# A change to a kernel

A Trainium2 kernel in raw Bass. Each change is traced through the code before it is run; then its result is given, and at the end why.

## The inputs

From the reference program:

~~~python
D_MODEL = 1024
BATCH = 1
SEQ = 256
DEPTH = 2
CTX_LEN = 256
GRID_W = 64
N_EVEN = (DEPTH + 1) // 2
N_ODD = DEPTH // 2
EPS = 1e-6
MLA_HEADS = 8
QK_NOPE = 64
QK_ROPE = 32
QK_HEAD = QK_NOPE + QK_ROPE
V_HEAD = 64
Q_LORA = 384
KV_LORA = 256
ROPE_BASE = 10000.0
Q_BLOCK = 128
FNET_GROUPS = 4
FNET_GROUP_W = 128
FNET_W = FNET_GROUPS * FNET_GROUP_W
CONF_GROUPS = 4
CONF_W = 512
CONF_WIDTH = 31
SC_W = 512
SC_WIDTH = 3
D_FF = -(-8 * D_MODEL // (3 * 256)) * 256
EVEN_KV_END = Q_LORA + KV_LORA + QK_ROPE
EVEN_IN = EVEN_KV_END + FNET_W
EVEN_MIX = MLA_HEADS * V_HEAD + FNET_W
ODD_IN = 2 * CONF_W + 3 * SC_W
ODD_MIX = CONF_W + SC_W
DEPTH_2 = 1
N_MIXERS = 2
N_MOD = 6
NORM_EPS = 1e-6
NA_HEADS = 16
NA_HEAD_DIM = D_MODEL // NA_HEADS
NA_WIN_H = 8
NA_WIN_W = 16
HY_FILTER_WIDTH = 64
HY_EMB_DIM = 33
HY_BANDS = (HY_EMB_DIM - 1) // 2
HY_SHORT_WIDTH = 3
HY_DECAY_TARGET = 1e-2
HY_SHORT_DECAY_PCT = 0.3
HY_LONG_DECAY_PCT = 1.5
D_FF_2 = 2816
FFN_CONV_WIDTH = 3
def setup_inputs(seed=0):
    out = dict(first_inputs(seed))
    for name, value in second_inputs(seed + 1).items():
        if name != "x":
            out[name + "_2"] = value
    return out
def setup_inputs(seed=0):
    import zlib
    import numpy as np
    out = dict(_drawn_inputs(seed))
    spreads = {}
    factors = {'ctx': 4.611,
     'a_q_ln_g': 8.0,
     'a_kv_ln_g': 8.0,
     'a_w_uq': 2.678,
     'a_w_uk': 2.957,
     'a_q_norm_g': 8.0,
     'a_k_norm_g': 8.0,
     'b_conf_dw_b': 8.0,
     'b_conf_ln_g': 7.388,
     'b_conf_ln_b': 8.0,
     'l0_norm1_2': 8.0,
     'l0_na_q_gain_2': 8.0,
     'l0_na_k_gain_2': 8.0,
     'l0_na_rpb_2': 8.0,
     'l0_ffn_conv_b_2': 31.669,
     'l0_norm2_2': 8.0}
    for name, (base, spread) in spreads.items():
        noise = np.random.default_rng([zlib.crc32(name.encode()), seed]).standard_normal(out[name].shape)
        drawn = base * np.exp(spread * noise) if base else spread * noise
        out[name] = jnp.asarray(drawn.astype(out[name].dtype))
    for name, factor in factors.items():
        out[name] = (out[name] * factor).astype(out[name].dtype)
    return out
~~~

## The kernel

This version passes the check below. Parts that the changes do not touch are left out, as marked.

~~~python
import math
from contextlib import ExitStack
import numpy as np
import concourse.bass as bass
from concourse import mybir
P = 128
D = 1024
KT = D // P
T = 256
F_FF = 2816
FT = F_FF // P
EPS = 1e-6
# ... lines 13 to 16 left out
CONF_K, SC_K, CG = 31, 3, 4
NA_H, NA_D, GRID_W, WIN = 16, 64, 64, 16
ROWS = T // GRID_W
TOEP = 2 * GRID_W - 1
DRS = 2 * ROWS - 1
MASKED = -1e30
BLK = KT * P
RING = 6
# ... lines 25 to 27 left out
POOL_CONV = (0, 2)
TAP_RING = 8
BIASES = 4
# ... lines 31 to 34 left out
W_IN1, N_IN1 = W_FF0 + 3 * FT, 20
W_OUT1 = W_IN1 + N_IN1
W_FF1 = W_OUT1 + KT
# ... lines 38 to 50 left out
def row_place(g):
    return ROW_GROUPS.index(g)
# ... lines 53 to 56 left out
def ada_issue_table():
    at = {RING + n: 17 + n for n in range(4)}
    at.update({14: 21, 17: 23, 18: 25, 19: 28, 20: 30, 21: 37, 22: 38, 23: 39, 24: 40, 25: 44, 35: 48})
    for w0, sums, first, cap in ((W_FF0, FF0_SUMS, 44, 96), (W_FF1, FF1_SUMS, 104, 132)):
        for i, n in enumerate(sums):
            m = first + AGRP + sum(sums[:i])
            if n:
                at[w0 + 13 + 6 * i] = min(cap, m + 2 * (n > 1))
# ... lines 65 to 79 stand in the diff
        out[name] = (at, at + n)
        at += n
    return out, at
PARAMS, N_PARAMS = columns([
    ("c", LAYERS * KT * 2), ("ada_b", LAYERS * MODS), ("norm1", LAYERS * KT), ("norm2", LAYERS * KT),
    ("q_ln", QL_T), ("kv_ln", KVL_T), ("q_norm", 1), ("k_norm", 1), ("k_nope", 1),
    ("conf_dw", CG * CONF_K), ("conf_b", CG), ("ln_g", CG), ("ln_b", CG), ("sc_dw", CG * SC_K),
# ... lines 87 to 91 left out
STATS, N_STAT = columns(
    [(("norm", n), 2) for n in range(8)] + [("kv", 4), ("ql", 2), ("mq", 2 * MLA_H), ("mk", 4 * MLA_H), (("conf", 0), CG), (("conf", 1), CG)]
    + [(("qk", j), 8 if j < 8 else 4) for j in range(16)])
SQ_ORDER = (0, 1, 5, 2, 3, 4, 6, 7)
# ... lines 96 to 98 left out
def constant_table():
# ... lines 100 to 125 left out
    both = np.stack([np.cos(w) * norm, -np.sin(w) * norm])
# ... lines 127 to 129 left out
    first = np.clip(q - WIN // 2, 0, GRID_W - WIN)[:, None]
    put("mask", np.where((k >= first) & (k < first + WIN), 0.0, MASKED))
    return t
def program(nc, weights, ada, xt_in, ctx1_in, ctx2_in, params_in, consts_in, rpb_in, out_t):
    fp, fr = mybir.dt.float32, mybir.dt.float32r
    ALU, ACT, AX = mybir.AluOpType, mybir.ActivationFunctionType, mybir.AxisListType
    MUL, ADD, SUB = ALU.mult, ALU.add, ALU.subtract
    ctx = ExitStack()
    with ctx:
        def sb(name, shape, dt=fp):
            return ctx.enter_context(nc.sbuf_tensor(name, shape, dt))
        def sem(name):
            return ctx.enter_context(nc.semaphore(name))
# ... lines 143 to 147 left out
        h_hi = sb("h_hi", [P, KT, 2 * T], fr)
        h_lo = sb("h_lo", [P, KT, 2 * T], fr)
# ... lines 150 to 178 left out
        bank = [ctx.enter_context(nc.psum_tensor(f"bank{i}", [P, 2 * T], fp)) for i in range(8)]
        def pc(name, j=0, n=1):
            c0, _ = PARAMS[name]
            return par[:, c0 + j:c0 + j + n]
# ... lines 183 to 199 left out
        confp = vals[:, 0:2, :].rearrange("p a b -> p (a b)")[:, 0:CG * 288].rearrange("p (g t) -> p g t", g=CG)
        cacc = vals[:, 2, :].rearrange("p (g t) -> p g t", g=CG)
        ccen = vals[:, 3, :].rearrange("p (g t) -> p g t", g=CG)
        tap = work[:, 1536:1536 + TAP_RING * T].rearrange("p (b t) -> p b t", b=TAP_RING)
# ... lines 204 to 206 left out
        bias = sb("bias", [P, BIASES, GRID_W, DRS])
# ... lines 208 to 211 left out
        s_par, s_con, s_x, s_ctx = sem("params_loaded"), sem("selectors_loaded"), sem("x_loaded"), sem("ctx_loaded")
        s_tab = sem("tables_loaded")
        w_loaded = [sem(f"w_loaded{i}") for i in range(RING)]
        a_loaded = [sem(f"a_loaded{i}") for i in range(AGRP)]
        hi_done, split_done, w_used = sem("w_hi_done"), sem("w_split_done"), sem("w_used")
        a_used = sem("ada_block_used")
        full = [sem(f"bank{i}_full") for i in range(8)]
        cs_ready, mod_ready, gain_ready = sem("cond_ready"), sem("mods_ready"), sem("gain_ready")
        const_ready, pads_ready = sem("const_ready"), sem("pads_ready")
        added, pool_taps = sem("squares_added"), sem("pool_taps")
        taps_made, rope_placed = sem("tap_products"), sem("rope_placed")
        ctx_sq = sem("context_sq")
        sq_ready, root_ready, inv_ready = sem("norm_sq"), sem("root_ready"), sem("root_inverted")
        ada_copied, ada_turned, ada_cleared = sem("ada_copied"), sem("ada_turned"), sem("ada_cleared")
        cond_copied = sem("cond_row_copied")
        ada_summed, sum_mods = sem("ada_block_summed"), sem("summed_mods_ready")
        krsq_ready, kr_taken, rope_ready = sem("rope_sq"), sem("rope_taken"), sem("rope_ready")
        tmp_ready, hhi_ready, hlo_ready = sem("norm_scaled"), sem("h_hi_ready"), sem("h_lo_ready")
        x_updated = sem("x_updated")
        lat_ready, lsq_ready, ltmp_ready = sem("latents_ready"), sem("latent_sq"), sem("latent_scaled")
        lhi_ready, llo_ready = sem("latent_hi"), sem("latent_lo")
        f1_ready, o_hi, o_lo = sem("dft1_ready"), sem("mix_hi"), sem("mix_lo")
        v_ready = sem("values_ready")
        usq_ready, unit_ready, head_ready = sem("unit_sq"), sem("unit_gained"), sem("head_ready")
        nmax_ready, exp_ready, rinv_ready, pT_ready, pv_done, o_copied, o_normed = (
            sem("nmax_ready"), sem("exp_ready"), sem("row_sums_inverted"), sem("probT_ready"), sem("pv_done"),
# ... lines 238 to 244 stand in the diff
        ff_act, ff_mul, ff_hi, ff_lo = sem("ff_activated"), sem("ff_product"), sem("ff_hi"), sem("ff_lo")
        ff_pad, ff_cv = sem("ff_padded"), sem("ff_convolved")
        dve_seq, act_seq = sem("dve_step"), sem("act_step")
        stored = sem("stored")
        acc_done = sem("down_bank_done")
        tiles, last_taken, made_count = {}, [None] * 8, [0] * 8
        def place_tile(name, b, taken, made=None):
            if made is None:
                made_count[b] += 1
                made = (full[b], made_count[b])
            tiles[name] = (b, made, last_taken[b])
# ... lines 256 to 263 left out
        def place_rows(g):
            n = row_place(g)
            place_tile(("rows", g), 2 if n in (1, 3) else 6, (ada_copied, n + 1), (a_used, AGRP * (n + 1)))
            place_tile(("columns", g), (3, 4)[n % 2] if n < 4 else 6, (mod_ready, n + 1), (ada_turned, n + 1))
# ... lines 268 to 296 left out
                place_tile((name, "tr", n), 2 + n % 2, (pT_ready, at0 + n + 1))
            for p in range(heads // 2):
                place_tile((name, "o", p), 4 + p % 2, (o_normed, at0 // 4 + p + 1))
        def place_ffn(layer):
            if layer == 0:
# ... lines 302 to 307 stand in the diff
            place_norm((2, 4, 7)[layer])
            if layer < 2:
                place_rows((24, 27)[layer])
            if layer == 1:
                place_tile(("inv", 5), 6, (tmp_ready, KT * 6))
            for b in range(4):
                place_tile(("acc", layer, b), b, (x_updated, KT * (2 * layer + 1) + 2 * b + 2),
                           used((W_FF0, W_FF1, W_FF2)[layer] + 3 * FT - 1))
            for s in range(2):
                place_tile(("up", layer, s), 4 + s, (ff_mul, FT * (layer + 1) + s + 1), used(-1))
        place_attention("mla", MLA_H, 0, 4)
# ... lines 319 to 325 stand in the diff
                     else (sg_ready, g + 1) if j < 8 else (scc_ready, g - 3))
            place_tile(("in1", j), j % 4, taken, used(W_IN1 + j))
        place_cond(1, 4)
        for half in range(2):
            place_tile(("csum", half), 4, (cen_ready, half + 1))
            place_stat(("conf", half), 5)
            place_tile(("inv", "conf", half), 5, (cn_ready, half + 1))
# ... lines 333 to 338 left out
        for half in range(2):
# ... lines 340 to 351 left out
        def wait_tile(eng, name):
            b, made, _ = tiles[name]
            eng.wait_ge(*made)
# ... lines 355 to 359 left out
        def wait_mods(eng, groups):
            eng.wait_ge(mod_ready, rows_before(groups))
            if sums_before(groups):
                eng.wait_ge(sum_mods, sums_before(groups))
        NORMS = [("x", T, 0, 0, 0), ("c", 0, 1, 0, 0), ("x", T, 0, 0, 1), ("x", T, 0, 1, 0),
                 ("x", T, 0, 1, 1), ("c", 0, 1, 2, 0), ("x", T, 0, 2, 0), ("x", T, 0, 2, 1)]
        UPDATES = [0, 0, 1, 2, 3, 4, 4, 5]
# ... lines 367 to 376 left out
        def _(sp):
# ... lines 378 to 382 left out
            def ada_to(n):
                while ada_next[0] < n:
                    m = ada_next[0]
                    s, old = m % AGRP, STREAM[m // AGRP - 1] if m >= AGRP else -1
                    if old in ROW_GROUPS:
                        sp.wait_ge(a_used, AGRP * row_place(old) + s + 1)
# ... lines 389 to 413 left out
        def _(pool):
            nc.gpsimd.memset(eps[:], EPS).then_inc(const_ready, 1)
            nc.gpsimd.memset(eps_q[:], QK * EPS).then_inc(const_ready, 1)
            def load_bias(h):
                if h >= BIASES:
                    pool.wait_ge(bias_used, h - (BIASES - 1))
                src = bass.AP(rpb_in.tensor, h * TOEP * DRS + (GRID_W - 1) * DRS,
# ... lines 421 to 423 left out
            def add_squares(n):
                v = sq_of(n)
                for k in range(1, POOLED[n]):
                    pool.wait_ge(*squared(n, k))
                    nc.gpsimd.tensor_tensor(v[:, 0, :], v[:, 0, :], v[:, k, :], ADD).then_inc(added, 1)
# ... lines 429 to 431 left out
            def mask_bias(h):
                pool.wait_ge(b_loaded[h % BIASES], 16 * (h // BIASES + 1))
                nc.gpsimd.tensor_tensor(bias[:, h % BIASES, :, :], bias[:, h % BIASES, :, :],
                                        cc("mask").unsqueeze(2).broadcast_to([P, GRID_W, DRS]), ADD)\
# ... lines 436 to 440 left out
            pool.wait_ge(o_lo, FN_T)
# ... lines 442 to 445 left out
            add_squares(3)
            for m, (g, k) in enumerate(POOL_TAPS):
                if k == 0:
                    continue
# ... lines 450 to 457 stand in the diff
            pool.wait_ge(ada_summed, AGRP * sums_before(24))
            for h in range(BIASES):
                load_bias(h)
            for h in range(BIASES):
# ... lines 462 to 469 left out
        def _(act):
# ... lines 471 to 477 left out
            def split_to(w):
                while hi_next[0] <= min(w, N_W - 1):
                    n = hi_next[0]
                    split_hi(n, n % RING, n // RING + 1)
                    hi_next[0] += 1
# ... lines 483 to 487 left out
            def root(name, width, bias=eps):
                b = wait_tile(act, ("sum", name))
                c0, c1 = STATS[name]
                nc.scalar.activation(stat[:, c0:c1], b[:, 0:c1 - c0], ACT.Sqrt, bias=bias[:], scale=1.0 / width)\
                    .then_inc(root_ready, 1)
            def ada_copy(g):
                b = wait_tile(act, ("rows", g))
                if row_place(g):
                    act.wait_ge(ada_turned, row_place(g))
                nc.scalar.copy(ada_s[:], b[:, :]).then_inc(ada_copied, 1)
# ... lines 498 to 501 left out
            def square(n, k):
                src, upd = NORMS[n][0], UPDATES[n]
# ... lines 504 to 515 left out
            def shift(n, k):
# ... lines 517 to 519 left out
                nc.scalar.activation(h_hi[:, k, c0:c0 + T], tmp[:, k, :], ACT.Identity, bias=sh).then_inc(hhi_ready, 1)
# ... lines 521 to 537 left out
            def exponential(name, at0, query_scale, n):
# ... lines 539 to 542 left out
                nc.scalar.activation(prob[:, n % PROBS, :], b[:, :], ACT.Exp, bias=nmax[:, n:n + 1],
                                     scale=query_scale(n), accum_out=rsum[:, n:n + 1]).then_inc(exp_ready, 1)
            def attention(name, heads, at0, o0, query_scale, w_next, begun=0):
# ... lines 546 to 552 left out
                def out_copied(p):
                    b = wait_tile(act, (name, "o", p))
                    if p >= 2:
                        act.wait_ge(o_lo, o0 + p - 1)
                    nc.scalar.copy(o_unit[:, p % 2, :], b[:, 0:T]).then_inc(o_copied, 1)
                def out_hi(p):
                    act.wait_ge(o_normed, at0 // 4 + p + 1)
                    nc.scalar.copy(h_hi[:, p, 0:T], o_unit[:, p % 2, :]).then_inc(o_hi, 1)
# ... lines 561 to 577 left out
            def ffn(layer):
                w0, g0 = (W_FF0, W_FF1, W_FF2)[layer], FT * layer
                split_to(w0 + LEAD - 1)
                def turn(i, splits_on=True):
# ... lines 582 to 584 left out
                    def activate(s):
# ... lines 586 to 589 left out
                        else:
# ... lines 591 to 593 left out
                            nc.scalar.copy(gpad[:, s, 1:T + 1], bank[b][:, 0:T]).then_inc(ff_pad, 1)
# ... lines 595 to 644 left out
            def latent_square(c0, src):
                nc.scalar.activation(lsq[:, c0:c0 + src.shape[1]], src, ACT.Square).then_inc(lsq_ready, 1)
# ... lines 647 to 687 left out
            def fourier_hi(g):
                b = wait_tile(act, ("dft2", g))
                nc.scalar.copy(h_hi[:, 4 + g, 0:T], b[:, 0:T]).then_inc(o_hi, 1)
# ... lines 691 to 711 left out
            warm(ACT.Sigmoid)
            made = [0]
            def tap_products(n):
                for m in range(made[0], made[0] + n):
                    g, k = POOL_TAPS[m]
# ... lines 717 to 728 stand in the diff
                act.wait_ge(cen_ready, half + 1)
                nc.scalar.activation(csq[:, g:g + 2, :], ccen[:, g:g + 2, :], ACT.Square).then_inc(csq_ready, 1)
            for j in range(N_IN1):
                split_to(W_IN1 + max(j + LEAD, 5))
                if j == 1:
# ... lines 734 to 741 stand in the diff
                        act.wait_ge(conf_ready, j // 2 - 1)
                    nc.scalar.activation(sgate[:, j // 2 % 2, :], b[:, 0:T], ACT.Sigmoid).then_inc(sg_ready, 1)
                elif 8 <= j < 16 and j % 2 == 0:
                    b = wait_tile(act, ("in1", j))
                    g = (j - 8) // 2
                    act.wait_ge(conf_ready, 4 if g < 2 else 4 + g - 1)
                    nc.scalar.copy(sgate[:, g % 2, :], b[:, 0:T]).then_inc(scc_ready, 1)
                elif j >= 16:
# ... lines 750 to 761 stand in the diff
            for half in range(2):
                act.wait_ge(cn_ready, half + 1)
                for g in (2 * half, 2 * half + 1):
                    nc.scalar.activation(cacc[:, g, :], ccen[:, g, :], ACT.Silu, bias=pc("ln_b", g), scale=pc("ln_g", g))\
                        .then_inc(conf_out, 1)
# ... lines 767 to 772 stand in the diff
            for k in range(KT):
                square(6, k)
            norm_root(6)
            norm(6)
            for j in range(17):
                if j < 16:
                    split_to(W_K2 + j + LEAD)
# ... lines 780 to 782 left out
                if j:
                    root(("qk", j - 1), NA_D)
            for half in range(2):
                split_to(W_V2 + 4 * half + 3 + LEAD - 1)
# ... lines 787 to 797 left out
        def _(dve):
            lo_next = [0]
            seq = [0]
            def step(ins):
                seq[0] += 1
                ins.then_inc(dve_seq, 1)
                dve.wait_ge(dve_seq, seq[0])
# ... lines 805 to 808 left out
            def split_to(w):
                while lo_next[0] <= min(w, N_W - 1):
                    n = lo_next[0]
                    split_lo(n, n % RING)
                    lo_next[0] += 1
            def ada_take(g):
                dve.wait_ge(ada_turned, row_place(g) + 1)
                at = PARAMS["ada_b"][0]
                mflat = mods[:].rearrange("p l m c -> p (l m) c")
                dst, b = mflat[:, AGRP * g:AGRP * (g + 1), :], par[:, at + AGRP * g:at + AGRP * (g + 1)]
                bank_of = bank[tiles["columns", g][0]]
                nc.vector.tensor_tensor(dst, bank_of[:, 0:2 * AGRP].rearrange("p (m c) -> p m c", c=2),
                                        b.unsqueeze(2).broadcast_to([P, AGRP, 2]), ADD).then_inc(mod_ready, 1)
            sums_next, bias_next = [0], [0]
            flat_mods = mods[:].rearrange("p l m c -> p (l m) c")
            def add_mod_biases(n):
                while bias_next[0] < n:
# ... lines 826 to 828 left out
                    nc.vector.tensor_tensor(of_group, of_group, pc("ada_b", AGRP * g, AGRP), ADD).then_inc(sum_mods, 1)
                    bias_next[0] += 1
            def sum_mod_blocks(n):
                for m in range(sums_next[0], sums_next[0] + n):
# ... lines 833 to 836 left out
                    dve.wait_ge(a_loaded[s], 16 * STREAM.index(g) + 16)
# ... lines 838 to 843 left out
            def invert(name):
                c0, c1 = STATS[name]
                dve.wait_ge(root_ready, STAT_ORDER.index(name) + 1)
                nc.vector.reciprocal(stat[:, c0:c1], stat[:, c0:c1]).then_inc(inv_ready, 1)
            def norm_gain(n):
                src, c0, col, layer, which = NORMS[n]
# ... lines 850 to 857 left out
                if n == 5:
                    dve.wait_ge(mod_ready, len(ROW_GROUPS))
# ... lines 860 to 864 left out
            def scale(n, k):
                v = ctxT if NORMS[n][0] == "c" else xT
                inv = wait_tile(dve, ("inv", n))
                nc.vector.scalar_tensor_tensor(out=tmp[:, k, :], in0=v[:, k, :], scalar=gain[:, k:k + 1],
                                               in1=inv[:, 0:T], op0=MUL, op1=MUL).then_inc(tmp_ready, 1)
            def shift_low(n, k):
                src, c0, col, layer, which = NORMS[n]
                m0 = 3 * KT * which
                dve.wait_ge(hhi_ready, KT * n + k + 1)
                nc.vector.scalar_tensor_tensor(
                    out=h_lo[:, k, c0:c0 + T], in0=tmp[:, k, :], scalar=mods[:, layer, m0 + k, col:col + 1],
                    in1=h_hi[:, k, c0:c0 + T].bitcast(fp), op0=ADD, op1=SUB).then_inc(hlo_ready, 1)
# ... lines 877 to 911 left out
            def attention(name, heads, at0, o0, w_next):
# ... lines 913 to 915 left out
                def out_normed(p):
                    b = wait_tile(dve, (name, "o", p))
                    dve.wait_ge(o_copied, at0 // 4 + p + 1)
                    nc.vector.tensor_tensor(o_unit[:, p % 2, :], o_unit[:, p % 2, :], b[:, T:2 * T], MUL).then_inc(o_normed, 1)
                def out_lo(p):
                    dve.wait_ge(o_hi, o0 + p + 1)
                    nc.vector.tensor_tensor(h_lo[:, p, 0:T], o_unit[:, p % 2, :], h_hi[:, p, 0:T].bitcast(fp), SUB)\
                        .then_inc(o_lo, 1)
# ... lines 924 to 926 left out
                for j in range(heads):
# ... lines 928 to 932 left out
                    if 1 <= j <= LEAD:
                        split_to(w_next + j - 1)
# ... lines 935 to 940 left out
                out_lo(heads // 2 - 2)
                out_normed(heads // 2 - 1)
                out_lo(heads // 2 - 1)
            def project_out(layer, w0):
# ... lines 945 to 950 stand in the diff
                                                   op0=MUL, op1=ADD).then_inc(x_updated, 1)
                if layer == 0:
                    invert(("norm", 5))
            def ffn(layer):
                w0, g0 = (W_FF0, W_FF1, W_FF2)[layer], FT * layer
                split_to(w0 + LEAD - 1)
                def turn(i, splits_on=True):
# ... lines 958 to 960 left out
                    def convolve(s):
                        at = PARAMS["ff_conv"][0]
                        nc.vector.tensor_copy(taps[:, s, :], par[:, bass.ds(8 * i + (at + 4 * s), 4)])\
                            .then_inc(dve_seq, 1)
                        dve.wait_ge(dve_seq, 2 * i + (seq[0] + s + 1))
# ... lines 966 to 968 left out
                        for m in (1, 2):
                            dve.wait_ge(ff_cv, 6 * i + (3 * s + m))
                            nc.vector.scalar_tensor_tensor(out=cv[:, s, m, :], in0=gpad[:, s, m:m + T],
                                                           scalar=taps[:, s, m:m + 1], in1=cv[:, s, m - 1, :],
                                                           op0=MUL, op1=ADD).then_inc(ff_cv, 1)
# ... lines 974 to 1030 left out
                for j in range(KT):
                    b, made, _ = tiles["acc", layer, j // 2]
                    if j < KT - 2:
                        dve.wait_ge(acc_done, (KT // 2 - 1) * layer + j // 2 + 1)
                    else:
                        dve.wait_ge(*made)
                    nc.vector.scalar_tensor_tensor(out=xT[:, j, :], in0=bank[b][:, (j % 2) * T:(j % 2 + 1) * T],
                                                   scalar=mods[:, layer, 5 * KT + j, 0:1], in1=xT[:, j, :],
                                                   op0=MUL, op1=ADD).then_inc(x_updated, 1)
            nc.vector.memset(bank[6][:, :], 0.0).then_inc(ada_cleared, 1)
            nc.vector.memset(bank[2][:, :], 0.0).then_inc(ada_cleared, 1)
# ... lines 1042 to 1046 left out
            dve.wait_ge(mod_ready, 2)
# ... lines 1048 to 1054 left out
            dve.wait_ge(mod_ready, 4)
# ... lines 1056 to 1066 left out
            def query_lo(k):
                dve.wait_ge(lhi_ready, k + 1)
                nc.vector.tensor_tensor(q_lo[k], tmp[:, 4 + k, :], q_hi[k].bitcast(fp), SUB).then_inc(llo_ready, 1)
            for j in range(N_IN0):
# ... lines 1071 to 1078 left out
                if j == 7:
                    inv = wait_tile(dve, ("inv", "ql"))
                    for k in range(QL_T):
                        nc.vector.scalar_tensor_tensor(out=tmp[:, 4 + k, :], in0=cq[:, k, :], scalar=pc("q_ln", k),
                                                       in1=inv[:, 0:T], op0=MUL, op1=MUL).then_inc(ltmp_ready, 1)
# ... lines 1084 to 1103 left out
            for k in range(KVL_T):
                nc.vector.scalar_tensor_tensor(
                    out=tmp[:, 2 * k:2 * k + 2, :].rearrange("p a t -> p (a t)"), in0=ckv[:, k, :],
                    scalar=pc("kv_ln", k), in1=inv[:, :], op0=MUL, op1=MUL).then_inc(ltmp_ready, 1)
            for k in range(KVL_T):
                dve.wait_ge(lhi_ready, QL_T + k + 1)
                nc.vector.tensor_tensor(h_lo[:, 2 * k:2 * k + 2, T:2 * T], tmp[:, 2 * k:2 * k + 2, :],
                                        h_hi[:, 2 * k:2 * k + 2, T:2 * T].bitcast(fp), SUB).then_inc(llo_ready, 1)
            def fourier_lo(g):
                b = wait_tile(dve, ("dft2", g))
                dve.wait_ge(o_hi, g + 1)
                nc.vector.tensor_tensor(h_lo[:, 4 + g, 0:T], b[:, 0:T], h_hi[:, 4 + g, 0:T].bitcast(fp), SUB)\
                    .then_inc(o_lo, 1)
# ... lines 1117 to 1143 left out
            for h in range(MLA_H):
                inv = wait_tile(dve, ("inv", "mk", h))
                dve.wait_ge(rope_placed, h + 1)
                nc.vector.tensor_tensor(keysT[0:QK, h, :], keysT[0:QK, h, :], inv[0:QK, :], MUL).then_inc(head_ready, 1)
# ... lines 1148 to 1156 left out
            tap_list = [(g, k) for g in range(CG) if g not in POOL_CONV for k in range(CONF_K)]
            taps_done, tap_seq = [0], {}
            def conv_taps(n):
                for g, k in tap_list[taps_done[0]:taps_done[0] + n]:
                    src = confp[:, g, 1 + k:1 + k + T]
                    wk = pc("conf_dw", CONF_K * g + k)
                    acc = bank[7][:, (k % 2) * T:(k % 2 + 1) * T]
                    if k < 2:
                        if g == tap_list[-1][0]:
                            dve.wait_ge(conv_done, 1)
                        ins = nc.vector.tensor_scalar(acc, src, wk, pc("conf_b", g) if k == 0 else 0.0, MUL, ADD)
                    else:
                        dve.wait_ge(dve_seq, tap_seq[k - 2])
                        ins = nc.vector.scalar_tensor_tensor(out=cacc[:, g, :] if k == CONF_K - 2 else acc, in0=src,
                                                             scalar=wk, in1=acc, op0=MUL, op1=ADD)
                    seq[0] += 1
                    tap_seq[k] = seq[0]
                    ins.then_inc(dve_seq, 1)
                    if k == CONF_K - 1:
# ... lines 1176 to 1181 stand in the diff
                dve.wait_ge(conf_ready, 4 + g + 1)
                for k in range(SC_K):
                    src = scp[:, g, k:k + T]
                    wk = pc("sc_dw", SC_K * g + k)
                    if k == 0:
                        ins = nc.vector.tensor_scalar(acc, src, wk, None, MUL)
                    else:
                        dve.wait_ge(dve_seq, tap_seq["short"])
                        ins = nc.vector.scalar_tensor_tensor(out=sacc[:, g, :] if k == SC_K - 1 else acc, in0=src,
                                                             scalar=wk, in1=acc, op0=MUL, op1=ADD)
                    seq[0] += 1
                    tap_seq["short"] = seq[0]
                    ins.then_inc(dve_seq, 1)
                    conv_taps(1)
                dve.wait_ge(dve_seq, tap_seq["short"])
            def centre(half):
                b = wait_tile(dve, ("csum", half))
                g = 2 * half
                nc.vector.scalar_tensor_tensor(
                    out=ccen[:, g:g + 2, :].rearrange("p g t -> p (g t)"), in0=b[:, :], scalar=-1.0 / P,
                    in1=cacc[:, g:g + 2, :].rearrange("p g t -> p (g t)"), op0=MUL, op1=ADD).then_inc(cen_ready, 1)
            def conf_normed(half):
                g = 2 * half
                inv = wait_tile(dve, ("inv", "conf", half))
                cg = ccen[:, g:g + 2, :].rearrange("p g t -> p (g t)")
                nc.vector.tensor_tensor(cg, cg, inv[:, :], MUL).then_inc(cn_ready, 1)
            def short_low(g):
                dve.wait_ge(o_hi, 8 + g + 1)
                nc.vector.tensor_tensor(h_lo[:, 4 + g, 0:T], sacc[:, g, :], h_hi[:, 4 + g, 0:T].bitcast(fp), SUB)\
                    .then_inc(o_lo, 1)
            for pad in (confp[:, :, 0:16], confp[:, :, 16 + T:], scp[:, :, 0:1], scp[:, :, 1 + T:]):
                step(nc.vector.memset(pad, 0.0))
            for j in range(N_IN1):
                split_to(W_IN1 + max(j + LEAD, 5))
                g = j // 2
                if j < 8 and j % 2:
                    b = wait_tile(dve, ("in1", j))
                    dve.wait_ge(sg_ready, g + 1)
                    nc.vector.tensor_tensor(confp[:, g, 16:16 + T], b[:, 0:T], sgate[:, g % 2, :], MUL)\
                        .then_inc(conf_ready, 1)
                    dve.wait_ge(conf_ready, g + 1)
                elif 8 <= j < 16 and j % 2:
# ... lines 1224 to 1226 left out
                    nc.vector.tensor_tensor(scp[:, g, 1:1 + T], b[:, 0:T], sgate[:, g % 2, :], MUL)\
                        .then_inc(conf_ready, 1)
                    short_conv(g)
                elif j >= 16:
                    g = j - 16
                    b = wait_tile(dve, ("in1", j))
# ... lines 1233 to 1261 stand in the diff
            norm(6)
            for j in range(17):
                if j < 16:
                    split_to(W_K2 + j + LEAD)
                    sum_mod_blocks(1)
# ... lines 1267 to 1270 left out
                    nc.vector.tensor_scalar(dst, b[:, 0:n], pc("na_k" if j < 8 else "na_q"), None, MUL)\
                        .then_inc(unit_ready, 1)
                    dve.wait_ge(unit_ready, 8 + j + 1)
                if j:
# ... lines 1275 to 1279 left out
                    nc.vector.scalar_tensor_tensor(out=dst, in0=dst, scalar=1.0 if i < 8 else NA_D ** -0.5,
                                                   in1=inv[:, 0:n], op0=MUL, op1=MUL).then_inc(head_ready, 1)
# ... lines 1282 to 1290 left out
        def _(pe):
# ... lines 1292 to 1299 left out
            def ada_rows(g, ks=range(KT)):
                b = bank[tiles["rows", g][0]]
                if ks[0] == 0:
                    if row_place(g) < 2:
                        pe.wait_ge(ada_cleared, row_place(g) + 1)
                    write_tile(pe, ("rows", g))
                for k in ks:
                    s, part = k // 2, k % 4
                    if k % 2 == 0:
                        pe.wait_ge(a_loaded[s], 16 * STREAM.index(g) + 16)
                    ins = nc.tensor.matmul(b[32 * part:32 * part + 2, :], cs[:, g // (MODS // AGRP), k, :],
                                           a_raw[:, s, (k % 2) * 512:(k % 2 + 1) * 512], start=(k < 4), stop=(k >= 4),
                                           tile_position=(0, 32 * part))
                    if k % 2:
                        ins.then_inc(a_used, 1)
            def ada_columns(g):
                b = write_tile(pe, ("columns", g))
                pe.wait_ge(ada_copied, row_place(g) + 1)
                for m in range(AGRP):
                    ins = nc.tensor.matmul(b[:, 2 * m:2 * m + 2], ada_s[:, m * P:(m + 1) * P], cc("of_cond"),
                                           start=True, stop=True)
                ins.then_inc(ada_turned, 1)
# ... lines 1322 to 1339 left out
            def norm_sums(n):
                b = write_tile(pe, ("sum", ("norm", n)))
                at = SQ_ORDER.index(n)
                ks = [0, *range(POOLED[n], KT)]
                ks = ks[1:] + ks[:1] if POOLED[n] < KT - 1 else ks
                for k in ks:
                    if k:
                        pe.wait_ge(*squared(n, k))
                    else:
                        pe.wait_ge(added, sum(POOLED[m] - 1 for m in SQ_ORDER[:at + 1]))
# ... lines 1350 to 1353 left out
            def norm_spread(n):
                pe.wait_ge(inv_ready, STAT_ORDER.index(("norm", n)) + 1)
# ... lines 1356 to 1366 left out
            def project(name, w, rhs, n, after_norm=None, between={}):
                b = write_tile(pe, name)
                split_ready(w)
                for k in range(KT):
                    if k in between:
                        between[k]()
                    if after_norm is not None:
                        pe.wait_ge(hlo_ready, KT * after_norm + k + 1)
                    a = wtile(w, k * P, P)
                    ins = split3(b[:, 0:n], a[0], a[1], rhs(h_hi, k), rhs(h_lo, k), k == 0, k == KT - 1)
                ins.then_inc(w_used, 1)
            def project_four(names, w, rhs, order, ready, between={}):
                banks = [write_tile(pe, name) for name in names]
                split_ready(w + len(names) - 1)
                for k in order:
                    if k in between:
                        between[k]()
                    pe.wait_ge(*ready(k))
                    for j, b in enumerate(banks):
                        a = wtile(w + j, k * P, P)
                        ins = split3(b[:, 0:T], a[0], a[1], rhs(h_hi, k), rhs(h_lo, k), k == order[0], k == order[-1])
                        if k == order[-1]:
                            ins.then_inc(w_used, 1)
            def both(h, k):
                return h[:, k, :]
            def xs(h, k):
# ... lines 1393 to 1439 left out
                    if j:
                        weigh(j - 1)
                weigh(heads - 1)
            def project_out(layer, w0):
# ... lines 1444 to 1452 stand in the diff
            def ffn(layer):
                w0, g0 = (W_FF0, W_FF1, W_FF2)[layer], FT * layer
                def turn(i):
                    def up(s):
# ... lines 1457 to 1461 left out
                        for e in range(2):
                            w = w0 + 2 * s + e
                            pe.wait_ge(split_done, 6 * i + (w + 1))
                            out = (bank[b][:, e * T:(e + 1) * T] if layer < 2 else bank[b][:, 0:T] if e
                                   else bank[tiles["gate", s][0]][:, 0:T])
                            for k in range(KT):
                                if s == 0 and e == 0:
                                    pe.wait_ge(hlo_ready, KT * (2, 4, 7)[layer] + k + 1)
# ... lines 1470 to 1478 left out
                            write_tile(pe, ("acc", layer, j // 2))
                        b = bank[tiles[("acc", layer, j // 2)][0]]
# ... lines 1481 to 1503 left out
            def first_products(ks):
                for k in ks:
                    pe.wait_ge(hlo_ready, k + 1)
# ... lines 1507 to 1539 left out
            for j in range(2, N_IN0):
# ... lines 1541 to 1550 left out
                if j == 6:
                    pe.wait_ge(inv_ready, STAT_ORDER.index("ql") + 1)
# ... lines 1553 to 1555 left out
            for g in range(FN_T):
# ... lines 1557 to 1561 left out
                if g == 1:
                    pe.wait_ge(inv_ready, STAT_ORDER.index("kv") + 1)
# ... lines 1564 to 1637 left out
            for t in range(4):
                b = write_tile(pe, ("v0", t))
                for k in range(KVL_T):
                    at = (2 * k + t // 2, T + (t % 2) * P)
# ... lines 1642 to 1645 left out
            pe.wait_ge(inv_ready, STAT_ORDER.index("mk") + 1)
# ... lines 1647 to 1651 left out
                if h in (3, 6):
                    pe.wait_ge(head_ready, 2)
                    scores("mla", latent_rows, h // 4)
            attention("mla", MLA_H, 0, latent_rows, lambda h, kt: vals0[:, kt, h * VH:(h + 1) * VH], 4, 2)
            project_out(0, W_OUT0)
# ... lines 1657 to 1663 stand in the diff
                b = write_tile(pe, ("csum", half))
                nc.tensor.matmul(b[:, :], ones.broadcast_to([P, P]),
                                 cacc[:, 2 * half:2 * half + 2, :].rearrange("p g t -> p (g t)"),
                                 start=True, stop=True).then_inc(full_of(("csum", half)), 1)
            def conf_squares(half):
                pe.wait_ge(csq_ready, half + 1)
                sums(("conf", half), [[csq[:, g, t * P:(t + 1) * P]] for g in (2 * half, 2 * half + 1) for t in range(2)],
                     ones)
            def conf_spread(half):
# ... lines 1673 to 1696 stand in the diff
            def key_part(j, c0, ks):
                b = bank[tiles["qk", j][0]]
                if c0 == 0 and ks[0] == 0:
                    write_tile(pe, ("qk", j))
                    split_ready(W_K2 + j)
                    pe.wait_ge(hlo_ready, 6 * KT)
                for k in ks:
                    if c0:
                        pe.wait_ge(hlo_ready, 6 * KT + k + 1)
                    a = wtile(W_K2 + j, k * P, P)
                    ins = split3(b[:, c0:c0 + T], a[0], a[1], h_hi[:, k, c0:c0 + T], h_lo[:, k, c0:c0 + T], k == 0,
# ... lines 1708 to 1715 left out
            def spread_qk(i):
                pe.wait_ge(inv_ready, STAT_ORDER.index(("qk", i)) + 1)
# ... lines 1718 to 1766 left out
    def across(at, m, tiles=None):
# ... lines 1768 to 1791 left out
    across(W_IN1, np.concatenate([woven(gate, a), woven(scc, sx), sb_], axis=1))
# ... lines 1793 to 1861 left out
~~~

## The check

Each version is built for the chip and then run in the instruction-level simulator with its race detector on. The run must end, and the outputs must be finite and agree with the reference within bounds. A version can fail by a data race, a semaphore race, a deadlock, NaN or inf, wrong values, a read of memory that it has not written, or a refusal by the build. The simulator fills memory that was never written with NaN and refuses most reads of bytes that still belong to an earlier tile.

## Change 1, to the kernel above

~~~diff
--- before.py
+++ after.py
@@ -65,15 +65,16 @@
                 at[w0 + 14 + 6 * i] = min(cap, m + n - (n != 2))
                 at[w0 + 16 + 6 * i] = min(cap, m + n)
     at[W_IN1 + 12] = 100
-    at[W_IN1 + 20] = 104
+    at[W_FF1] = 104
     at[W_FF1 + 12] = 108
     for j in range(16):
         at[W_K2 + 4 + RING + j] = min(N_A, 132 + j)
     return at
 ADA_ISSUED = ada_issue_table()
-POOL_TAPS = [(g, k) for g in POOL_CONV for k in range(CONF_K)]
+POOL_K = 26
+POOL_TAPS = [(g, k) for g in POOL_CONV for k in range(POOL_K)]
 def added_to(m):
-    return m - m // CONF_K
+    return POOL_K * (m // POOL_K) + max(1, m % POOL_K)
 def columns(sizes):
     out, at = {}, 0
     for name, n in sizes:
@@ -238,7 +239,7 @@
             sem("heads_copied"), sem("heads_normed"))
         sg_ready, conf_ready, cen_ready, csq_ready = (
             sem("sigmoid_ready"), sem("gated"), sem("centred"), sem("centred_sq"))
-        conv_done = sem("conv_group_done")
+        conv_done, base_ready = sem("conv_group_done"), sem("conv_base_ready")
         cn_ready, conf_out, scc_ready, sc_out = sem("conf_normed"), sem("conf_silu"), sem("scc_ready"), sem("short_out")
         b_loaded = [sem(f"bias_loaded{i}") for i in range(BIASES)]
         bias_ready, bias_used = sem("bias_masked"), sem("bias_used")
@@ -302,6 +303,7 @@
                 place_stat(("norm", 5), 4)
             if layer == 1:
                 last_taken[6] = last_taken[7] = (conv_done, 2)
+                place_rows(26)
             for j in range(KT):
                 place_tile(("out", layer, j), j % 4, (x_updated, 2 * KT * layer + j + 1),
                            used((W_OUT0, W_OUT1, W_OUT2)[layer] + j))
@@ -319,7 +321,6 @@
         place_ffn(0)
         place_norm(3)
         place_rows(25)
-        place_rows(26)
         for j in range(N_IN1):
             g = j // 2
             taken = ((sc_out, j - 15) if j >= 16 else (conf_ready, g + 1) if j % 2
@@ -450,8 +451,12 @@
                 pool.wait_ge(taps_made, m + 1)
                 if k > 1:
                     pool.wait_ge(pool_taps, added_to(m - 1))
-                nc.gpsimd.tensor_tensor(cacc[:, g, :], cacc[:, g, :], tap[:, m % TAP_RING, :], ADD)\
-                    .then_inc(pool_taps, 1)
+                first = tap[:, (m - 1) % TAP_RING, :] if k == 1 else cacc[:, g, :]
+                nc.gpsimd.tensor_tensor(cacc[:, g, :], first, tap[:, m % TAP_RING, :], ADD).then_inc(pool_taps, 1)
+                if k == POOL_K - 1:
+                    pool.wait_ge(pool_taps, added_to(m))
+                    pool.wait_ge(base_ready, POOL_CONV.index(g) + 1)
+                    nc.gpsimd.tensor_tensor(cacc[:, g, :], cacc[:, g, :], ccen[:, g, :], ADD).then_inc(pool_taps, 1)
             add_squares(4)
             add_squares(6)
             pool.wait_ge(s_tab, 16)
@@ -717,12 +722,9 @@
                     src, wk = confp[:, g, 1 + k:1 + k + T], pc("conf_dw", CONF_K * g + k)
                     if k == 0:
                         act.wait_ge(conf_ready, g + 1)
-                        ins = nc.scalar.activation(cacc[:, g, :], src, ACT.Identity, bias=pc("conf_b", g), scale=wk)
-                    else:
-                        if m >= TAP_RING:
-                            act.wait_ge(pool_taps, added_to(m - TAP_RING))
-                        ins = nc.scalar.activation(tap[:, m % TAP_RING, :], src, ACT.Copy, scale=wk)
-                    ins.then_inc(taps_made, 1)
+                    if m >= TAP_RING:
+                        act.wait_ge(pool_taps, added_to(m - TAP_RING))
+                    nc.scalar.activation(tap[:, m % TAP_RING, :], src, ACT.Copy, scale=wk).then_inc(taps_made, 1)
                 made[0] += n
             def centred_square(half):
                 g = 2 * half
@@ -734,8 +736,6 @@
                     ada_copy(25)
                 if j == 4:
                     cond_copy(1)
-                if j == 7:
-                    ada_copy(26)
                 if j < 8 and j % 2 == 0:
                     b = wait_tile(act, ("in1", j))
                     if j >= 4:
@@ -750,12 +750,12 @@
                     g = j - 16
                     act.wait_ge(sc_out, g + 1)
                     nc.scalar.copy(h_hi[:, 4 + g, 0:T], sacc[:, g, :]).then_inc(o_hi, 1)
-                if j == 12:
+                if j == 15:
                     centred_square(0)
-                if j == 13:
-                    root(("conf", 0), P)
                 if j >= 2:
-                    tap_products(min(5, CONF_K * (1 + (j > 6)) - made[0]))
+                    tap_products(max(0, min(5 + 17 * (j - 2) // 6, len(POOL_TAPS)) - made[0]))
+            root(("conf", 0), P)
+            split_to(W_OUT1 + 5)
             centred_square(1)
             root(("conf", 1), P)
             warm(ACT.Silu)
@@ -767,6 +767,7 @@
                 for g in (2 * half, 2 * half + 1):
                     act.wait_ge(conf_out, g + 1)
                     nc.scalar.copy(h_hi[:, g, 0:T], cacc[:, g, :]).then_inc(o_hi, 1)
+            ada_copy(26)
             project_out(W_OUT1, 4)
             ffn(1)
             warm(ACT.Sqrt)
@@ -945,6 +946,8 @@
                 wait_mods(dve, 12 * layer + 6)
                 for j in range(KT):
                     split_to(w0 + max(j + LEAD, 5))
+                    if layer == 1 and j == 6:
+                        ada_take(26)
                     b = wait_tile(dve, ("out", layer, j))
                     nc.vector.scalar_tensor_tensor(out=xT[:, j, :], in0=b[:, 0:T],
                                                    scalar=mods[:, layer, 2 * KT + j, 0:1], in1=xT[:, j, :],
@@ -1176,6 +1179,24 @@
                         dve.wait_ge(dve_seq, tap_seq[k])
                         nc.vector.tensor_tensor(cacc[:, g, :], cacc[:, g, :], acc, ADD).then_inc(conv_done, 1)
                 taps_done[0] = min(len(tap_list), taps_done[0] + n)
+            def conv_base(g):
+                acc = bank[6][:, 0:T]
+                for k in range(POOL_K, CONF_K):
+                    src = confp[:, g, 1 + k:1 + k + T]
+                    wk = pc("conf_dw", CONF_K * g + k)
+                    if k == POOL_K:
+                        ins = nc.vector.tensor_scalar(acc, src, wk, pc("conf_b", g), MUL, ADD)
+                    else:
+                        dve.wait_ge(dve_seq, tap_seq["base"])
+                        ins = nc.vector.scalar_tensor_tensor(out=ccen[:, g, :] if k == CONF_K - 1 else acc, in0=src,
+                                                             scalar=wk, in1=acc, op0=MUL, op1=ADD)
+                    if k == CONF_K - 1:
+                        ins.then_inc(base_ready, 1)
+                    else:
+                        seq[0] += 1
+                        tap_seq["base"] = seq[0]
+                        ins.then_inc(dve_seq, 1)
+                        conv_taps(conv_due)
             def short_conv(g):
                 acc = bank[6][:, (g % 2) * T:(g % 2 + 1) * T]
                 conv_taps(1)
@@ -1233,29 +1254,31 @@
                     nc.vector.tensor_tensor(sacc[:, g, :], b[:, 0:T], sacc[:, g, :], MUL).then_inc(sc_out, 1)
                     if g:
                         short_low(g - 1)
-                if 3 <= j < 16:
-                    conv_taps(max(0, min(5 * (j - 2), CONF_K * (1 + (j >= 7))) - taps_done[0]))
-                if j == 1:
+                if j == 2:
+                    conv_due = 0
+                    conv_base(POOL_CONV[0])
+                if j == 6:
+                    conv_due = 1
+                    conv_base(POOL_CONV[1])
+                if 3 <= j < 19:
+                    conv_taps(max(0, min(4 * (j - 2), CONF_K * (1 + (j >= 7))) - taps_done[0]))
+                if j == 2:
                     ada_take(25)
-                if j == 8:
-                    ada_take(26)
-                if j == 11:
+                if j == 14:
                     centre(0)
-                if j == 13:
-                    invert(("conf", 0))
-                if j == 14:
-                    conf_normed(0)
-                if j == 15:
-                    conv_taps(len(tap_list) - taps_done[0])
-                if j == 19:
-                    centre(1)
+            invert(("conf", 0))
+            split_to(W_OUT1 + 5)
             short_low(CG - 1)
+            centre(1)
+            conf_normed(0)
             invert(("conf", 1))
-            conf_normed(1)
-            for g in range(CG):
-                dve.wait_ge(o_hi, 12 + g + 1)
-                nc.vector.tensor_tensor(h_lo[:, g, 0:T], cacc[:, g, :], h_hi[:, g, 0:T].bitcast(fp), SUB)\
-                    .then_inc(o_lo, 1)
+            for half in range(2):
+                if half:
+                    conf_normed(1)
+                for g in (2 * half, 2 * half + 1):
+                    dve.wait_ge(o_hi, 12 + g + 1)
+                    nc.vector.tensor_tensor(h_lo[:, g, 0:T], cacc[:, g, :], h_hi[:, g, 0:T].bitcast(fp), SUB)\
+                        .then_inc(o_lo, 1)
             project_out(1, W_OUT1)
             norm(4)
             ffn(1)
@@ -1444,9 +1467,16 @@
                 def mixed_ready(k):
                     return (o_lo, 8 * layer + (1 + (k if layer == 2 else (k + 4) % KT)))
                 order = list(range(KT)) if layer == 2 else [4, 5, 6, 7, 0, 1, 2, 3]
-                between = {6: lambda: conf_squares(1), 0: lambda: conf_spread(1)} if layer == 1 else {}
+                def second_half_sums():
+                    conf_squares(1)
+                    ada_rows(26, range(4))
+                    conf_spread(1)
+                between = {5: lambda: conf_sum(1), 7: lambda: conf_spread(0), 0: second_half_sums,
+                           2: lambda: ada_rows(26, range(4, KT))} if layer == 1 else {}
                 project_four([("out", layer, j) for j in range(4)], w0, mixed, order, mixed_ready, between)
                 for j in range(4, KT):
+                    if layer == 1 and j == 6:
+                        ada_columns(26)
                     project(("out", layer, j), w0 + j, mixed, T)
                 if layer == 0:
                     norm_sums(5)
@@ -1657,7 +1687,7 @@
             norm(2, 24)
             ffn(0)
             norm(3, 25)
-            project_four([("in1", j) for j in range(4)], W_IN1, xs, range(KT), lambda k: (hlo_ready, 3 * KT + k + 1))
+            project_four([("in1", j) for j in range(2)], W_IN1, xs, range(KT), lambda k: (hlo_ready, 3 * KT + k + 1))
             def conf_sum(half):
                 pe.wait_ge(conv_done, half + 1)
                 pe.wait_ge(pool_taps, added_to(CONF_K * (half + 1) - 1))
@@ -1673,24 +1703,16 @@
                 pe.wait_ge(inv_ready, STAT_ORDER.index(("conf", half)) + 1)
                 c0 = STATS["conf", half][0]
                 spread(("inv", "conf", half), [column(c0 + t) for t in range(4)])
-            for j in range(3, N_IN1):
-                if j == 3:
+            for j in range(2, N_IN1):
+                project(("in1", j), W_IN1 + j, xs, T)
+                if j == 2:
                     ada_columns(25)
-                if j > 3:
-                    project(("in1", j), W_IN1 + j, xs, T)
                 if j == 4:
                     cond_spread(1)
-                if j == 6:
-                    ada_rows(26)
-                if j == 8:
-                    ada_columns(26)
-                if j == 13:
+                if j == 14:
                     conf_sum(0)
-                if j == 15:
+                if j == 17:
                     conf_squares(0)
-                if j == 16:
-                    conf_spread(0)
-            conf_sum(1)
             project_out(1, W_OUT1)
             norm(4, 27)
             ffn(1)
~~~

### Trace

1. Hunks in order.
   - Issue table: key `W_IN1 + 20` is respelled `W_FF1`. `POOL_K = 26` shortens `POOL_TAPS`, and `added_to` gets a new formula.
   - A new semaphore `base_ready`.
   - `place_rows(26)` moves into the layer-1 branch after `last_taken[6] = last_taken[7] = (conv_done, 2)`; the old placement goes.
   - Pool: the first add takes two `tap` slots; a final add of `ccen` joins per group.
   - ACT: every tap product goes to `tap`; `ada_copy(26)`, `root`, `centred_square` and tap counts move.
   - DVE: `ada_take(26)` moves to project_out; `conv_base` is added on bank 6; centring and normalising move later.
   - PE: `between` gains conf_sum(1), conf_spread(0), and rows 26; `project_four` covers two names; conf calls move and `conf_sum(1)` leaves its place after the main loop. `conf_sum` itself appears as context.

2. Issue table: `N_IN1` is 20 and KT is 8, so `W_OUT1 = W_IN1 + 20`, and `W_FF1 = W_OUT1 + 8`. The key therefore moves eight blocks later, not merely to a new spelling. Group 26 is now consumed inside project_out 1, before `W_FF1`. Whether the loading gate holds depends on omitted loader lines, so nothing is concluded here.

3. Increments of `pool_taps`. `POOL_TAPS` holds groups 0 and 2 with k from 0 to 25, so m runs 0..51. At k = 0 the loop continues with no add. For k = 1..25 there are 25 adds, each `.then_inc(pool_taps, 1)`. At k = 25 the base add gives one more. Group 0 ends at 26, group 2 at 52.

4. The Pool's own waits. At m = 2, `added_to(1)` = 1, which is the add of k = 1. At m = 13, `added_to(12)` = 12. At m = 25, the pre-wait is `added_to(24)` = 24, and the base add waits `added_to(25)` = 25, then `base_ready` 1. For group 2, m = 28 waits `added_to(27)` = 26 + 1 = 27, reached by the add at m = 27. The last wait is `added_to(51)` = 26 + 25 = 51. These are all reached.

5. Does ACT overwrite a ring slot too early? m = 8 waits `added_to(0)` = 1: slot 0 is read by the k = 1 add, which is increment 1. m = 34 waits `added_to(26)` = 27, the add at m = 27 that reads slots 26 % 8 = 2 and 3. m = 51 waits `added_to(43)` = 26 + 17 = 43. All match the read of the slot in question. Pool's k = 1 add waits `taps_made` m + 1, which covers both slots since ACT is a strict FIFO, as the Trainium skill's PSUM page states.

6. ACT tap quotas: at j = 2 the target is 5; at j = 10 it is 5 + 136 // 6 = 27; at j = 19 it is min(5 + 289 // 6, 52) = min(53, 52) = 52. All 52 products are issued. At j = 10, group 2 begins at m = 26, and its `conf_ready` 3 comes from DVE at j = 5. No shortage.

7. `conv_base`: for k = 26 it writes bank 6 columns 0:256; k = 27..29 accumulate there, each waiting `dve_seq`; k = 30 writes `ccen[:, g, :]` and raises `base_ready`. Group 0 runs at j = 2 after conf_ready 1, group 2 at j = 6 after conf_ready 3. Operands have one PSUM tensor input, legal on VectorE. Pool reads and writes only SBUF. Who next writes `ccen`? `centre(half)`, after the `csum` matmul, which follows conf_sum's `pool_taps` wait.

8. Does bank 6 hold anything else at j = 2? DVE runs `conv_base(0)` before `ada_take(25)`, and PE issues `ada_columns(25)` after in1 block 2. `place_rows` gives bank 6 to rows and columns whose place is 4 or more. `ROW_GROUPS` is left out, though waits for `mod_ready` 2 and 4 suggest four earlier groups. If group 25 sits there, nothing printed orders PE's columns write against DVE's accumulator in the same bank. That is a possible PSUM race, not settled by the printed lines.

9. Remaining uses of `added_to`. `conf_sum` on PE reads `pe.wait_ge(pool_taps, added_to(CONF_K * (half + 1) - 1))`, unchanged, with `CONF_K` = 31. Under the old formula half 1 gave 61 - 61 // 31 = 60, matching 2 × 30 adds. Under the new one, half 0: m = 30, 26 × 1 + max(1, 4) = 30. That exceeds group 0's final 26, but Pool reaches 30 after four adds of group 2, so PE only waits longer.

10. Could half 0's longer wait block? It asks for four adds of group 2, fed by ACT taps through m = 30. At ACT j = 11, the target is 5 + 153 // 6 = 30; at j = 12, 33, so products through index 30 exist by j = 12. PE calls conf_sum(0) after in1 block 14, and ACT's waits on in1 blocks up to 14 are already fed. This half passes.

11. Half 1: m = 61, 61 // 26 = 2 and 61 % 26 = 9, so the wait is 52 + 9 = 61. Step 3 gives a total of 52, and no other printed instruction raises `pool_taps`. The Pool code printed around the loop uses `added` and other semaphores.

12. Is the call reached? `between = {5: lambda: conf_sum(1), ...}` in `project_out(1)`, with order [4, 5, 6, 7, 0, ...], so `between[5]()` fires on the second k. PE then waits for 61 forever. DVE's `centre(1)` needs `csum` 1, ACT's `centred_square(1)` needs `cen_ready` 2, and the output projection never finishes.

13. Later places: `ada_rows(26)` and its columns follow this wait on PE, so `ada_copy(26)` and `ada_take(26)` cannot run either. The reordered normalisation is also behind it.

14. Weighing: the wait for 61 against a maximum of 52 is certain on every schedule. The bank 6 overlap would come earlier but rests on an unprinted table. The forecast is that the run hangs at `conf_sum(1)`, with the PSUM race as the rival.

Verdict before the run: it deadlocks (chance of passing: 3 in 100).

### Result

The version failed with a data race.

~~~text
PsumBankConflict: PSUM bank conflict (core 0): DVE WRITE(bank6) and the earlier PE WRITE(bank6) both use PSUM bank 6, partitions 0-31, and nothing orders them: the earlier instruction is PE instruction #2604 and engine DVE is only synchronized with PE instructions through #2576.
Prior Instruction I-7697 :  PE Matmult out=[dt.float32@bank6_set+6:[[512, 128], [1, 2]]] in=[dt.float32@con_set+140:[[1998, 128], [1, 2]], dt.float32@ada_s_set+384:[[512, 128], [1, 128]]] start_tensor_calc=True stop_tensor_calc=True tile_size=(128, 128) tile_position=(0, 0)  update:S[ada_turned]++1
Current Instruction I-4319 : DVE TensorScalarPtr out=[dt.float32@bank6_set:[[512, 128], [1, 256]]] in=[dt.float32@vals_set+27:[[4096, 128], [1, 256]], dt.float32@par_set+274:[[486, 128], [1, 1]], dt.float32@par_set+372:[[486, 128], [1, 1]]] op0=AluOpType.mult reverse0=False op1=AluOpType.add reverse1=False apply_transpose=False is_tensor_scalar_addr=False is_scalar_tensor_tensor=False is_tensor_tensor_scan=False negate_second_output=False  update:S[dve_step]++1
~~~

## Trying a fix

Step 8 left this race open. PE #2604 is the fourth of `ada_columns(25)`'s matmuls into bank 6; DVE's write at `vals_set+27` is `conv_base(0)`, k = 26, ahead of `ada_take(25)`'s wait. Take first. Step 11's unreachable 61 also needs mending: each Pool group now gives `POOL_K` increments.

~~~diff
--- before.py
+++ after.py
@@ -1256,4 +1256,6 @@
                         short_low(g - 1)
                 if j == 2:
+                    ada_take(25)
+                    dve.wait_ge(mod_ready, row_place(25) + 1)
                     conv_due = 0
                     conv_base(POOL_CONV[0])
@@ -1263,6 +1265,4 @@
                 if 3 <= j < 19:
                     conv_taps(max(0, min(4 * (j - 2), CONF_K * (1 + (j >= 7))) - taps_done[0]))
-                if j == 2:
-                    ada_take(25)
                 if j == 14:
                     centre(0)
@@ -1691,5 +1691,5 @@
             def conf_sum(half):
                 pe.wait_ge(conv_done, half + 1)
-                pe.wait_ge(pool_taps, added_to(CONF_K * (half + 1) - 1))
+                pe.wait_ge(pool_taps, POOL_K * (half + 1))
                 b = write_tile(pe, ("csum", half))
                 nc.tensor.matmul(b[:, :], ones.broadcast_to([P, P]),
~~~

`ada_take(25)` waits for the columns matmuls, and the `mod_ready` wait completes its read before `conv_base` overwrites bank 6. PE needs nothing from `conv_base` before those matmuls, so no cycle appears. `conf_sum` now waits for 26 and 52, the exact ends of the Pool groups. The remaining risk is a third fault in the moved group 26 or in the normalisation, whose loader and helper lines are partly left out; the printed bank 5 and bank 6 orders agree. Chance of passing: 77 in 100.

The patched version passed the check.

The run confirms both printed cures: bank 6 is written after group 25's take, and PE waits for 26 and 52; no chip ran it. No order is undone elsewhere. `conv_base(POOL_CONV[0])` gives up its overlap with `ada_columns(25)`. The separate `mod_ready` wait was not tested alone, so the run does not show that it is needed beside the moved take.

## Why change 1 failed

The deciding rule comes from the message and the Trainium skill's PSUM page: two engines on one bank and quadrant need ordering, whichever columns they touch. Before the change, DVE took group 25 at j == 1, ahead of bank 6's next printed DVE write, in `short_conv`. A chip is exposed too: that page reports a collision error and dropped writes, and in the reported order the DVE write covers columns 0 to 7 before `ada_take(25)` reads them.

The second fault, which the race hid, has its own rule: a wait for at least a count is met only if the increments reach that count.

The trace in hindsight. Step 8 reached the right pair, then left it as "not settled by the printed lines", and step 14 ranked it below the hang. The printed code settles it. In the printed lines `mod_ready` is raised only by `ada_take`, and DVE passes `dve.wait_ge(mod_ready, 4)` before the `N_IN0` loop, so four groups precede group 25. Its place is at least 4, where `place_rows` gives `(3, 4)[n % 2] if n < 4 else 6`, bank 6. The order is then missing on every schedule, and the pair is met at in1 block 2, before `conf_sum(1)`.

Step 1 calls the key `W_IN1 + 20` respelled, which is false; step 2 already corrects it, since `W_FF1` is eight blocks later.

The arithmetic of steps 9, 11 and 12 recounts correctly. That hang was never run by itself, because the race stopped the failing version first and one patch mended both; the patched version asks for `POOL_K * (half + 1)`.

Step 7 did not ask how the second `conv_base` waits for the first one's last read of bank 6. DVE's own `dve.wait_ge(conf_ready, g + 1)` at j == 3 already waits for a DVE instruction queued behind those reads, and the same wait at j == 7 stands between the second `conv_base` and `short_conv`. No fault is shown there.

To carry over. When a change gives a PSUM bank a new writer, list the bank's other tiles, and find the wait that each earlier tile's reader performs; a take left below the new writer leaves its wait there with it. Bound an unprinted table index from printed semaphore counts before calling the bank unknown.
